# A change to a kernel

A Trainium2 kernel in raw Bass. Each change is traced through the code before it is run; then its result is given, and at the end why.

## The inputs

From the reference program:

~~~python
D_MODEL = 1024
BATCH = 1
SEQ = 512
DEPTH = 1
CHUNK = 64
EPS = 1e-6
ADA_PARTS = 6
M_HEADS = 4
M_HEAD_DIM = 256
M_WIDTH = M_HEADS * M_HEAD_DIM
CONV_WIDTH = 4
F_BIAS_LO = 3.0
F_BIAS_HI = 6.0
D_HEADS = 4
D_QK_DIM = 128
D_V_DIM = 2 * D_QK_DIM
D_QK_WIDTH = D_HEADS * 2 * D_QK_DIM
D_V_WIDTH = D_HEADS * D_V_DIM
Q_BLOCK = 128
IN_WIDTH = 2 * M_WIDTH + M_WIDTH + M_WIDTH + 2 * M_HEADS + 2 * D_QK_WIDTH + D_V_WIDTH + 2 * D_MODEL
P_HEADS = 8
N_KEYS = 128
N_EXPERTS = N_KEYS * N_KEYS
P_TOPK = 16
P_QUERY_DIM = 256
P_HALF = P_QUERY_DIM // 2
P_TOKEN_BLOCK = 128
kernel_name = "hybrid_mlstm_diffattn_peer_block"
_drawn_inputs = setup_inputs
def setup_inputs(seed: int = 0) -> dict:
    key = jax.random.key(seed)
    ks = jax.random.split(key, 26)
    f32 = jnp.float32
    def nrm(k, shape, scale):
        return jax.random.normal(k, shape, f32) * scale
    def gain(k, width):
        return 1.0 + nrm(k, (DEPTH, width), 0.05)
    f_bias = jnp.linspace(F_BIAS_LO, F_BIAS_HI, M_HEADS, dtype=f32)
    b_if = jnp.concatenate([nrm(ks[9], (DEPTH, M_HEADS), 0.1),
                            f_bias + nrm(ks[10], (DEPTH, M_HEADS), 0.1)], axis=-1)
    return {
        "x": nrm(ks[0], (BATCH, SEQ, D_MODEL), 1.0),
        "c": nrm(ks[1], (BATCH, D_MODEL), 1.0),
        "w_ada": nrm(ks[2], (DEPTH, D_MODEL, ADA_PARTS * D_MODEL), 0.5 * D_MODEL ** -0.5),
        "b_ada": nrm(ks[3], (DEPTH, ADA_PARTS * D_MODEL), 0.01),
        "g_pre_mix": gain(ks[4], D_MODEL),
        "g_post_mix": gain(ks[5], D_MODEL),
        "g_pre_ffn": gain(ks[6], D_MODEL),
        "g_post_ffn": gain(ks[7], D_MODEL),
        "w_in": nrm(ks[8], (DEPTH, D_MODEL, IN_WIDTH), D_MODEL ** -0.5),
        "b_if": b_if,
        "conv_w": nrm(ks[11], (DEPTH, CONV_WIDTH, 2 * M_WIDTH), CONV_WIDTH ** -0.5),
        "conv_b": nrm(ks[12], (DEPTH, 2 * M_WIDTH), 0.01),
        "m_head_gain": gain(ks[13], M_WIDTH),
        "lam_q1": nrm(ks[14], (DEPTH, D_QK_DIM), 0.1),
        "lam_k1": nrm(ks[15], (DEPTH, D_QK_DIM), 0.1),
        "lam_q2": nrm(ks[16], (DEPTH, D_QK_DIM), 0.1),
        "lam_k2": nrm(ks[17], (DEPTH, D_QK_DIM), 0.1),
        "d_head_gain": gain(ks[18], D_V_WIDTH),
        "w_br_m": nrm(ks[19], (DEPTH, M_WIDTH, D_MODEL), M_WIDTH ** -0.5),
        "w_br_d": nrm(ks[20], (DEPTH, D_V_WIDTH, D_MODEL), D_V_WIDTH ** -0.5),
        "w_out": nrm(ks[21], (DEPTH, D_MODEL, D_MODEL), D_MODEL ** -0.5),
        "w_query": nrm(ks[22], (DEPTH, D_MODEL, P_HEADS * P_QUERY_DIM), D_MODEL ** -0.5),
        "sub_keys": nrm(ks[23], (DEPTH, P_HEADS, 2, N_KEYS, P_HALF), P_HALF ** -0.5),
        "expert_u": nrm(ks[24], (DEPTH, N_EXPERTS, D_MODEL), D_MODEL ** -0.5),
        "expert_v": nrm(ks[25], (DEPTH, N_EXPERTS, D_MODEL), (P_HEADS * P_TOPK) ** -0.5),
    }
def setup_inputs(seed=0):
    import zlib
    import numpy as np
    out = dict(_drawn_inputs(seed))
    spreads = {}
    factors = {'g_post_ffn': 4.135, 'conv_b': 7.845}
    for name, (base, spread) in spreads.items():
        noise = np.random.default_rng([zlib.crc32(name.encode()), seed]).standard_normal(out[name].shape)
        drawn = base * np.exp(spread * noise) if base else spread * noise
        out[name] = jnp.asarray(drawn.astype(out[name].dtype))
    for name, factor in factors.items():
        out[name] = (out[name] * factor).astype(out[name].dtype)
    return out
~~~

## The kernel

This version passes the check below. Parts that the changes do not touch are left out, as marked.

~~~python
import math
from contextlib import ExitStack
import numpy as np
import concourse.bass as bass
# ... lines 5 to 10 stand in the diff
AX_X = mybir.AxisListType.X
P = 128
D = 1024
T = 512
KD = D // P
NT = T // P
EPS = 1e-6
HEADS = 4
DH = 256
DQK = 128
CHUNK = 64
CONV = 4
PH = 8
NK = 128
TOPK = 16
HALVES = 2
GC = 256
LAM_INIT = 0.8 - 0.6 * math.exp(-0.3 * 0)
NEG = -3.0e38
C_QK, C_MV, C_MO, C_IF = 0, 2 * D, 3 * D, 4 * D
C_DQ = C_IF + 2 * HEADS
C_DV, C_GM, C_GD = C_DQ + 2 * D, C_DQ + 3 * D, C_DQ + 4 * D
R_BADA, R_GPREMIX, R_GPOSTMIX, R_GPREFFN, R_GPOSTFFN, R_CONVB, R_C, NROWS_A = 0, 48, 56, 64, 72, 80, 96, 104
R_CONVW, R_MGAIN, R_DGAIN, NROWS_B = 0, 64, 72, 80
def wait(eng, sem, value):
    if isinstance(value, int) and value <= 0:
        return
    eng.wait_ge(sem, value)
def pairs(eng, count, peel, peel_last=False):
    first, end = int(peel), count - int(peel_last)
    if peel:
        yield 0
    if end == first + 1:
# ... lines 44 to 47 left out
    if peel_last and count > first:
        yield count - 1
# ... lines 50 to 52 left out
class Alloc:
# ... lines 54 to 61 left out
    def sb(self, name, shape, dt=F32):
        return self.stack.enter_context(self.nc.sbuf_tensor(f"{self.tag}_{name}", shape, dt))
    def ps(self, name, shape, dt=F32):
        return self.stack.enter_context(self.nc.psum_tensor(f"{self.tag}_{name}", shape, dt))
# ... lines 66 to 89 left out
def head_block(nc, con, slots, A, x_src, hi, lo):
    pairs_of, by_pe = [(p, KD // 2 + p) for p in range(KD // 2)], (0, 1, 2, 3)
    order = [g for pair in pairs_of for g in pair]
    with Alloc(nc, "head") as al:
# ... lines 94 to 100 left out
        row = [al.sb(f"row{i}", [1, GC]) for i in range(2)]
# ... lines 102 to 110 left out
        rows_in, rows_b_in, consts, cols_ready, silu_ready = map(
# ... lines 112 to 116 left out
        acc_step, summed_up, ada_done, scale_done, lam_in, lam_prod, lam_sum, lam_exp, lam_done = map(
            al.sem, ("acc_step", "summed_up", "ada_done", "scale_done", "lam_in", "lam_prod", "lam_sum", "lam_exp",
                     "lam_done"))
        summed, meaned, powed, normed, turned, modded, hi_done, lo_done, row_done, row_kept = map(
# ... lines 121 to 126 left out
        def _(sp):
# ... lines 128 to 148 left out
            for half, sems in enumerate(([landed[g] for g in order[-2:]], late)):
                ks = slice(half * KD // 2, (half + 1) * KD // 2)
# ... lines 151 to 155 left out
        def _(pool):
# ... lines 157 to 160 left out
            pool.iota(con.iota[:], pattern=[[1, P]], base=0, channel_multiplier=0,
# ... lines 162 to 165 left out
            pool.affine_select(out=con.sel[:], in_=con.sel[:], compare_op=ALU.is_equal, fill=0.0, base=0,
# ... lines 167 to 170 left out
        def _(pe):
# ... lines 172 to 185 left out
            def turn_columns(g):
                if g in by_pe:
                    i = in_turn.index(g)
                    pe.wait_ge(row_kept, i + 1)
                    src, one, inner = row[i % 2], con.ones[0:1, 0:1], slice(0, 1)
                else:
                    i = vec.index(g)
                    pe.wait_ge(acc_step, KD * (i + 1))
                    src, one, inner = acc[i % 2], con.ones[:, 0:1], slice(0, P)
# ... lines 195 to 222 left out
        def _(act):
# ... lines 224 to 231 left out
            for p, pair in enumerate(pairs_of):
                for g in pair:
                    if g in by_pe:
# ... lines 235 to 237 left out
                        act.activation(row[n_pe % 2][:], ps_row[n_pe % 2][0:1, 0:GC], ACT.Copy).then_inc(row_kept, 1)
# ... lines 239 to 251 left out
        def _(dve):
# ... lines 253 to 260 left out
            def low(k):
                dve.wait_ge(modded, k + 1)
                dve.wait_ge(hi_done, k + 1)
                dve.tensor_tensor(lo[:, k], h[:, k % HBUF], as_f32(hi[:, k]), ALU.subtract).then_inc(lo_done, 1)
            i, turned_at = 0, []
            for p, pair in enumerate(pairs_of):
# ... lines 267 to 280 left out
                ks = slice(2 * p, 2 * p + 2)
# ... lines 282 to 296 left out
            dve.scalar_tensor_tensor(out=con.lam[:], in0=esum[:, 0:1], scalar=LAM_INIT, in1=esum[:, 1:2],
                                     op0=ALU.add, op1=ALU.subtract).then_inc(lam_done, 1)
# ... lines 299 to 311 left out
def project_block(nc, tag, slots, sections, make, ada=None, following=None, split_first=False):
    with Alloc(nc, tag) as al:
        raw, landed, base = slots.raw, slots.landed, 16 * slots.loads
        whi, wlo = slots.whi, slots.wlo
        before = 0 if split_first else 1
# ... lines 317 to 320 left out
        al.freed = freed
        empty_vector, empty_scalar = make(al)
        if ada:
# ... lines 324 to 327 left out
            ada_in, acc_step, summed_up, ada_done = map(al.sem, ("ada_in", "acc_step", "summed_up", "ada_done"))
# ... lines 329 to 334 left out
        parts = [slice(k, k + 2) for k in range(0, KD, 2)]
# ... lines 336 to 362 left out
        def _(pool):
            for kind, groups, load, operand, gb, ub, per in plan:
                for it in pairs(pool, groups // 2, gb == 0):
                    for s in range(2):
# ... lines 367 to 369 left out
                        pool.tensor_tensor(wlo[s][:], raw[s][:], as_f32(whi[s][:]), ALU.subtract).then_inc(w_lo, 1)
            if following:
                pool.wait_ge(w_hi, g0 + 1 - before)
                pool.tensor_tensor(wlo[0][:], raw[0][:], as_f32(whi[0][:]), ALU.subtract).then_inc(w_lo, 1)
        @block.tensor
        def _(pe):
            for kind, groups, load, operand, gb, ub, per in plan:
                for it in pairs(pe, groups // 2, gb == 0):
                    for s in range(2):
# ... lines 379 to 382 left out
                        for c in range(per):
# ... lines 384 to 386 left out
                            for k in range(KD):
# ... lines 388 to 392 left out
                                if kind != "N":
                                    cs = slice(c * P, (c + 1) * P)
# ... lines 395 to 397 left out
                                else:
                                    ts = slice(c * P, (c + 1) * P)
# ... lines 400 to 432 left out
        def _(dve):
            if split_first:
                dve.wait_ge(landed[0], base + 16)
            for n, part in enumerate(parts if split_first else ()):
# ... lines 437 to 439 left out
                dve.tensor_tensor(wlo[0][:, part], raw[0][:, part], as_f32(whi[0][:, part]),
                                  ALU.subtract).then_inc(lo_sem, 1)
# ... lines 442 to 461 left out
class Aside:
    GROUPS, UNITS = 4, 8
    def __init__(self, al, slots, load, hT, dst, bank):
# ... lines 465 to 468 left out
        self.hi_done, self.lo_done, self.unit_done, self.unit_kept = map(
# ... lines 470 to 475 left out
    def split_hi(self, act, g, part):
        ks = slice(part * KD // 2, (part + 1) * KD // 2)
# ... lines 478 to 481 left out
    def split_lo(self, dve, g, part):
        ks = slice(part * KD // 2, (part + 1) * KD // 2)
        dve.wait_ge(self.hi_done, 2 * (g - 1) + part + 1)
        dve.tensor_tensor(self.wlo[g % 2][:, ks], self.slots.raw[g % 2][:, ks], as_f32(self.whi[g % 2][:, ks]),
                          ALU.subtract).then_inc(self.lo_done, 1)
    def products(self, pe, u, quarter):
        g, s, cs = u // 2, u // 2 % 2, slice(u % 2 * P, (u % 2 + 1) * P)
# ... lines 489 to 545 left out
def mlstm_block(nc, con, slots, load, hT, sg, following, qk, v, out_gate, pre, y_hi, y_lo):
# ... lines 547 to 557 left out
    with Alloc(nc, "mlstm") as al:
# ... lines 559 to 575 left out
        (act_pre, dve_pre, ones_done, cols_t, col_done, floor_done, gb_done, ex_done, ee_done, mask_done, s_done,
         pt_done, pv_done, den_done, cell_done, ss_done, ms_done, pow_done, y_done, tr_done, tmp_done, hi_done,
         lo_done) = map(al.sem, (
# ... lines 579 to 685 left out
        def _(dve):
            dve.wait_ge(act_pre, 3)
            dve.scalar_tensor_tensor(out=lf, in0=gates[:, 1], scalar=0.0, in1=logf, op0=ALU.min,
                                     op1=ALU.subtract).then_inc(dve_pre, 1)
# ... lines 690 to 693 left out
            dve.tensor_tensor(a[:], gates[:, 0], fsum[:], ALU.subtract).then_inc(dve_pre, 1)
# ... lines 695 to 697 left out
            dve.scalar_tensor_tensor(out=nm[:], in0=fsum[:], scalar=-1.0, in1=g[:], op0=ALU.mult,
                                     op1=ALU.subtract).then_inc(dve_pre, 1)
# ... lines 700 to 704 left out
            def exponents(n):
# ... lines 706 to 709 left out
                dve.tensor_scalar(ex[n % 2][:, 0:w], gb[:, h, i * P:T], a_col[:, i, h:h + 1], 0.0, ALU.subtract,
# ... lines 711 to 736 left out
            for n in range(N + LATE):
# ... lines 738 to 758 left out
                for h in behind(n, LATE):
                    for c in range(2):
                        dve.wait_ge(hi_done, 2 * h + c + 1)
                        dve.tensor_tensor(y_lo[:, 2 * h + c], tmp[:, c], as_f32(y_hi[:, 2 * h + c]),
                                          ALU.subtract).then_inc(lo_done, 1)
                for h in behind(n, 0):
                    cells(h)
def gated_branch_block(nc, tag, slots, load, y, sg, merged, following, m_hl=None, ada=None):
    def make(al):
        prod = [al.sb(f"prod{i}", [P, T]) for i in range(2)]
        added, m_hi_done, m_lo_done, sig_done = map(al.sem, ("added", "m_hi_done", "m_lo_done", "sig_done"))
        def vector(dve, units_of, units):
            for sec, it, s, c, u, bank, freed in units_of:
# ... lines 772 to 776 left out
                else:
# ... lines 778 to 784 left out
                    dve.tensor_tensor(m_hl[1][:, ch], prod[c][:], as_f32(m_hl[0][:, ch]),
                                      ALU.subtract).then_inc(m_lo_done, 1)
# ... lines 787 to 812 left out
def attention_block(nc, con, slots, load, hT, sg, following, qk, v, y_hi, y_lo):
# ... lines 814 to 823 left out
    with Alloc(nc, "attn") as al:
# ... lines 825 to 835 left out
        (s_done, masked, max_done, nb_done, p_done, rs_done, w_done, p1_done, a_done, at_done, awt_done, o_done,
         ss_done, ms_done, pow_done, y_done, tr_done, hi_done, lo_done) = map(al.sem, (
# ... lines 838 to 923 left out
        def _(dve):
# ... lines 925 to 935 left out
            def weights(n):
# ... lines 937 to 945 left out
                dve.scalar_tensor_tensor(out=aw[:, 0:w], in0=p[n % 2][0][:, 0:w], scalar=rs[n % 2][:, 0:1],
                                         in1=p1w[:, 0:w], op0=ALU.mult, op1=ALU.subtract).then_inc(a_done, 1)
# ... lines 948 to 958 left out
            for n in range(N + 3):
# ... lines 960 to 969 left out
                for h, c in ended(n - 1):
                    dve.wait_ge(hi_done, 2 * h + c + 1)
                    gain = con.cols_b[:, R_DGAIN + 2 * h + c:R_DGAIN + 2 * h + c + 1]
                    dve.scalar_tensor_tensor(out=y_lo[:, 2 * h + c], in0=ps_y[:], scalar=gain,
                                             in1=as_f32(y_hi[:, 2 * h + c]), op0=ALU.mult,
                                             op1=ALU.subtract).then_inc(lo_done, 1)
# ... lines 976 to 989 left out
def middle_block(nc, con, x_src, y, x1, hi, lo):
    with Alloc(nc, "mid") as al:
# ... lines 992 to 1004 left out
        (diag_done, spread, row_done, ss_done, ms_done, pow_done, yg_done, sum_done, stored, normed, turned, modded,
         hi_done, even_lo, odd_lo) = map(al.sem, (
             "diag_done", "spread", "row_done", "ss_done", "ms_done", "pow_done", "yg_done", "sum_done", "stored",
# ... lines 1008 to 1018 left out
        def _(act):
# ... lines 1020 to 1022 left out
            def keep_row(row, k):
                act.wait_ge(spread, k + 1)
                act.activation(row[:, k % KD * P:(k % KD + 1) * P], ps[k % 2][:], ACT.Copy).then_inc(row_done, 1)
# ... lines 1026 to 1044 left out
        def _(pool):
# ... lines 1046 to 1048 left out
            for k in range(1, KD, 2):
                pool.wait_ge(hi_done, k + 1)
                pool.tensor_tensor(lo[:, k], h[:, k % HBUF], as_f32(hi[:, k]), ALU.subtract).then_inc(odd_lo, 1)
        @block.tensor
        def _(pe):
# ... lines 1054 to 1056 left out
            for k in range(2 * KD):
                pe.wait_ge(diag_done, k + 1)
                wait(pe, row_done, k - 1)
                pe.matmul(ps[k % 2][:], con.ones[:], diag[k % 2][:], start=True, stop=True).then_inc(spread, 1)
# ... lines 1061 to 1071 left out
        def _(dve):
            def diagonal(col, k):
                wait(dve, spread, k - 1)
# ... lines 1075 to 1098 left out
            for k in range(KD):
                dve.wait_ge(modded, k + 1)
                dve.tensor_copy(hi[:, k], h[:, k % HBUF]).then_inc(hi_done, 1)
                if k % 2 == 0:
                    dve.wait_ge(hi_done, k + 1)
                    dve.tensor_tensor(lo[:, k], h[:, k % HBUF], as_f32(hi[:, k]), ALU.subtract).then_inc(even_lo, 1)
class Consts:
    def __init__(self, al):
        self.ident, self.ones = al.sb("ident", [P, P]), al.sb("ones", [P, P])
        self.iota, self.pow_half = al.sb("iota", [P, P]), al.sb("pow_half", [P, 8])
# ... lines 1109 to 1117 left out
def mixer(nc, con, slots, A, hT, x1):
    x, w = A["x"].rearrange("b s d -> (b s) d"), A["w_in"][0]
    w_br_m, w_br_d = w_group(A["w_br_m"][0], 0), w_group(A["w_br_d"][0], 0)
    with Alloc(nc, "mix") as al:
        merged, sg = al.sb("merged", [P, KD, T]), al.sb("sg", [P, KD, T])
        with Alloc(nc, "pre") as ap:
            out_gate, pre = merged, ap.sb("pre", [P, HEADS, T])
            with Alloc(nc, "m_in") as ai:
                qk, v = ai.sb("qk", [P, 2 * KD, T]), ai.sb("v", [P, NT, HEADS, DH + 1])
# ... lines 1127 to 1133 left out
        with Alloc(nc, "d_in") as ai:
            qk, v = ai.sb("qk", [P, 2 * KD, T]), ai.sb("v", [P, NT, HEADS, DH + 1])
# ... lines 1136 to 1157 left out
U_RING, R_STEPS, G_STEPS, G_TOK = 4, 12, 16, 8
TD = T - P
ND = TD // P
SLOTS = PH * TOPK
ROWS = 4
NEXP = NK
class Routing:
    def __init__(self, ai, store):
        flat = store.rearrange("p a b -> p (a b)")
        self.taken = 0
        def part(shape, dt=F32):
            size = shape[0] * shape[1]
# ... lines 1170 to 1173 left out
            return ap.rearrange("p (a b) -> p a b", b=shape[1])
        self.top = [part([HC, TOPK]) for t in range(NT)]
        self.ix = [part([HC, TOPK], U32) for t in range(NT)]
        self.sc = [part([NT * HALVES, NK]) for i in range(2)]
        self.struck = part([NT * HALVES, NK])
        self.kept, self.found, self.searched = map(ai.sem, ("kept", "found", "searched"))
    def search(self, dve, h, piece):
        sc, struck, lo8, hi8 = self.sc[h % 2], self.struck, slice(0, 8), slice(8, 16)
# ... lines 1182 to 1210 left out
def query_block(nc, con, slots, ring, A, hT, qry, keys, rt, uhi, ulo, cut_hi, cut_lo):
    with Alloc(nc, "query") as al:
# ... lines 1213 to 1215 left out
        keys_t = al.sb("keys_t", [P, HC, NK])
        bank = [al.ps(f"bank{i}", [P, T]) for i in range(4)]
        ps = [al.ps(f"ps{i}", [P, 4, NK]) for i in range(4)]
        freed = [al.sem(f"freed{i}") for i in range(4)]
        keys_in, w_hi, w_lo, units, turned, keys_kept, scored = map(al.sem, (
# ... lines 1221 to 1224 left out
        def _(sp):
            for i in range(2):
                half = A["sub_keys"][0][i * PH // 2:(i + 1) * PH // 2]
                sp.dma_start(keys[i], half.rearrange("h c n d -> n (h c) d")).then_inc(keys_in, 16)
# ... lines 1229 to 1235 left out
        def _(pool):
            for g in range(1, PH):
                pool.wait_ge(w_hi, g)
                pool.tensor_tensor(wlo[g % 2][:], raw[g % 2][:], as_f32(whi[g % 2][:]), ALU.subtract).then_inc(w_lo, 1)
        @block.tensor
        def _(pe):
            def group(g):
# ... lines 1243 to 1245 left out
                for c in range(2):
                    b = (2 * g + c) % 4
                    wait(pe, freed[b], g // 2)
                    cs, i = slice(c * P, (c + 1) * P), 0
# ... lines 1250 to 1266 left out
            for q in range(4):
                for m in range(4):
                    mm = pe.transpose(ps[q][:, m, :], keys[q // 2][:, 4 * (q % 2) + m, :], con.ident[:])
# ... lines 1270 to 1277 left out
        def _(act):
# ... lines 1279 to 1284 left out
            for g in range(PH):
# ... lines 1286 to 1295 left out
                if g == PH - 2:
                    act.wait_ge(ring.u_in[0], 16)
                    act.activation(uhi[0][:], ring.tile[0].rearrange("p (k n) -> p k n", k=KD), ACT.Copy).then_inc(cut_hi, 1)
            keep_scores(PH - 1)
        @block.vector
        def _(dve):
# ... lines 1302 to 1308 left out
            dve.tensor_tensor(ulo[0][:], ring.tile[0].rearrange("p (k n) -> p k n", k=KD), as_f32(uhi[0][:]),
                              ALU.subtract).then_inc(cut_lo, 1)
class Gathered:
    def __init__(self, al):
# ... lines 1313 to 1317 left out
        self.idx_done, self.dot_done, self.raw_done, self.coef_done, self.acc_done = map(
# ... lines 1319 to 1343 left out
            dve.tensor_scalar(self.acc[:], v, self.coef[:, 0:1], None, ALU.mult).then_inc(self.acc_done, 1)
        else:
            dve.wait_ge(self.acc_done, r)
            dve.scalar_tensor_tensor(out=self.acc[:], in0=v, scalar=self.coef[:, r:r + 1], in1=self.acc[:],
                                     op0=ALU.mult, op1=ALU.add).then_inc(self.acc_done, 1)
PAIR_BLOCKS = (0, 0, 1, 16), (16, 1, 4, 8), (40, 4, 8, 4), (56, 8, 16, 1)
PAIRS = 64
N_SEARCH = LATE_HEADS * PIECES
N_ROUTE = N_SEARCH + NT * R_STEPS
N_MID, N_HOT = 4, TD // G_TOK
N_HOT0 = N_ROUTE + N_MID
N_TAIL = NEXP - N_HOT0 - N_HOT
LAST_FLUSH = [N_HOT0 + N_HOT + 4 * (i + 1) for i in range(4)]
def slots_of_steps():
    inside = [[] for n in range(NEXP)]
    r = 0
    for n in range(N_SEARCH + R_STEPS + 4, NEXP):
        if (n < N_ROUTE and n % 4 == 0) or N_ROUTE <= n < N_HOT0 or (N_HOT0 <= n < N_HOT0 + N_HOT and n % 2 == 0) or (n >= N_HOT0 + N_HOT and n % 4 != 3):
            inside[n].append(r)
            r += 1
    outside = [[] for n in range(NEXP)]
    left, over = SLOTS - r, NEXP - 8
    for n in range(over):
        if (n + 1) * left // over > n * left // over:
            outside[n].append(r)
            r += 1
    assert r == SLOTS
    return inside, outside
IN_AT, OUT_AT = slots_of_steps()
RING = U_RING
G_RUN = 4 * 8 * G_TOK
def experts_block(nc, con, ring, hot, hot_all, stage, early, got, rt, A, hT, acts, gmat, x1, dst, vhi, vlo, cut_hi, cut_lo):
    u = A["expert_u"]
# ... lines 1377 to 1383 stand in the diff
            ap = spare[:, taken[0]:taken[0] + size]
            taken[0] += size
            if dt != F32:
                ap = ap.bitcast(dt)
            return ap.rearrange("p (a b) -> p a b", b=shape[1])
        cand, cand2 = part([PH, PAIRS]), part([PH, PAIRS])
        pick = [part([SLOTS, TOPK]) for c in range(2)]
        ixf = [part([HC, TOPK]) for i in range(2)]
        best, bpos, eg, ge = part([PH, TOPK]), part([PH, TOPK], U32), part([PH, TOPK]), part([PH, TOPK])
        shifted = [part([PH, TOPK], U32) for i in range(3)]
# ... lines 1394 to 1400 stand in the diff
        kept, ranked, picked = [al.sem(f"kept{i}") for i in range(4)], al.sem("ranked"), al.sem("picked")
# ... lines 1402 to 1411 stand in the diff
        x = al.sb("x", [P, NT, D])
        v, vexp, v_in = ring.tile, A["expert_v"][0], ring.v_in
# ... lines 1414 to 1419 stand in the diff
        (vhi_done, vlo_done, wt_done, whi_done, wlo_done, used, x_in, ss_done, chain_done, pow_done, yg_done, dve_sum,
         pool_sum, stored, ss0_done, ms0_done, pow0_done, y0_done, sum0_done) = map(al.sem, (
             "vhi_done", "vlo_done", "wt_done", "whi_done", "wlo_done", "used", "x_in", "ss_done", "chain_done",
             "pow_done", "yg_done", "dve_sum", "pool_sum", "stored", "ss0_done", "ms0_done", "pow0_done", "y0_done",
             "sum0_done"))
        END = NEXP - 7
        block = al.block()
        assert N_TAIL > 0 and N_TAIL % 4 == 0
        STAGES, RANKS = 10, 9
        @block.sync
        def _(sp):
            def every(n):
                if n >= 4:
                    sp.wait_ge(lo_done, n - 3)
                    sp.dma_start(raw[n % U_RING], u[n * P:(n + 1) * P, :]).then_inc(landed[n % U_RING], 16)
                    sp.wait_ge(gelu_done, n - 3)
                    sp.dma_start(acts[(n - 4) * P:(n - 3) * P, :], act_t[n % 4][:]).then_inc(kept[n % 4], 16)
            def gates(gi, q):
                if q >= 12:
                    flush(gi, 0, q - 12)
                if 4 <= q < 8 and gi > 0:
                    flush(gi - 1, 1, q - 4)
            def flush(gi, h, piece):
                rows, some = slice(piece * NK // 4, (piece + 1) * NK // 4), slice(piece * NK // 16, (piece + 1) * NK // 16)
                sp.wait_ge(staged, 2 * (G_STEPS * gi + 8 * h + 8))
                sp.dma_start(gmat[some, 2 * gi + h].rearrange("g j x -> j g x"),
                             stage[h][:, rows, :].rearrange("p (g i) t -> p g (i t)", i=4)).then_inc(flushed[h], 16)
            for n in range(NEXP):
                every(n)
                if N_HOT0 <= n < N_HOT0 + N_HOT:
                    gates((n - N_HOT0) // G_STEPS, (n - N_HOT0) % G_STEPS)
                elif n in LAST_FLUSH:
                    flush(N_HOT // G_STEPS - 1, 1, LAST_FLUSH.index(n))
            sp.wait_ge(g_done, 2 * N_HOT)
            for h in range(2):
                sp.wait_ge(flushed[h], 64 * (N_HOT // G_STEPS))
            sp.dma_start(g4[0], gmat[0].rearrange("b j x -> j b x")).then_inc(g_in[0], 16)
            for n in range(NEXP, NEXP + 4):
                m, rows = n - NEXP, slice((n - NEXP) * P, (n - NEXP + 1) * P)
# ... lines 1459 to 1463 left out
                sp.dma_start(acts[(n - 4) * P:(n - 3) * P, :], act_t[n % 4][:]).then_inc(kept[n % 4], 16)
            for i in range(4):
                sp.wait_ge(kept[i], 16 * NEXP // 4)
            sp.dma_start(g4[1], gmat[1].rearrange("b j x -> j b x")).then_inc(g_in[1], 16)
            for n in range(RING, NEXP):
                s, rows = n % RING, slice(n * P, (n + 1) * P)
# ... lines 1470 to 1473 left out
                if s == RING - 1 and n + 1 < NEXP:
                    k = (n + 1) // RING
                    sp.dma_start(g4[k % 2], gmat[k].rearrange("b j x -> j b x")).then_inc(g_in[k % 2], 16)
                if n == NEXP // 2:
                    for t in range(NT):
                        sp.dma_start(x[:, t], x1[t * P:(t + 1) * P, :]).then_inc(x_in, 16)
            sp.wait_ge(sum0_done, 1)
            sp.dma_start(dst[0:P, :], x[:, 0]).then_inc(stored, 16)
            for t in range(ND):
                sp.wait_ge(dve_sum, t + 1)
                sp.wait_ge(pool_sum, t + 1)
                sp.dma_start(dst[(t + 1) * P:(t + 2) * P, :], x[:, t + 1]).then_inc(stored, 16)
            sp.wait_ge(stored, 16 * NT)
        @block.tensor
        def _(pe):
            def every(n, s):
                pe.wait_ge(lo_done, n + 1)
                wait(pe, gelu_done, n - 1)
                i = 0
                for k in range(KD):
                    for a, m in ((uhi, hT[0]), (uhi, hT[1]), (ulo, hT[0])):
                        mm = pe.matmul(ps_u[s % 2][:, 0:TD], a[s % 2][:, k, :], m[:, k, P:T], start=(i == 0),
                                       stop=(i == 3 * KD - 1))
                        i += 1
                mm.then_inc(u_done, 1)
            def turn_slots(tt):
                pe.wait_ge(keys_done, 2 * tt + 2)
                pe.wait_ge(chosen, STAGES * (tt + 1))
                wait(pe, slots_done, tt - 1)
                for i, src in enumerate((key[0], key[1], gate[tt % 2])):
                    mm = pe.transpose(ps_g[0][:, i, :], flat(src), con.ident[:])
                mm.then_inc(slots_t, 1)
            def gates(gi, q):
                m = G_STEPS * gi + q
                pe.wait_ge(hot_done, m + 1)
# ... lines 1509 to 1516 stand in the diff
                if n in (N_SEARCH + 2 * R_STEPS + 1, N_SEARCH + 3 * R_STEPS + 1):
                    turn_slots((n - N_SEARCH) // R_STEPS - 1)
            turn_slots(NT - 1)
            pe.wait_ge(slots_done, ND)
            for gi in pairs(pe, N_HOT // G_STEPS, True):
                for q in range(G_STEPS):
                    every(N_HOT0 + G_STEPS * gi + q, q)
                    gates(gi, q)
            for it in pairs(pe, N_TAIL // 4, False, True):
                for s in range(4):
                    every(N_HOT0 + N_HOT + 4 * it + s, s)
            for it in pairs(pe, NEXP // RING, True, True):
                for s in range(RING):
                    n = RING * it + s
                    first, last = isinstance(n, int) and n == 0, isinstance(n, int) and n == NEXP - 1
                    pe.wait_ge(vlo_done, n + 1)
                    pe.wait_ge(wlo_done, n + 1)
                    for t in range(ND):
                        ts = slice(t * P, (t + 1) * P)
                        for i, (w, m) in enumerate(((whi, vhi), (whi, vlo), (wlo, vhi))):
                            for h in range(2):
                                mm = pe.matmul(out[t][h][:], w[s][:, ts], m[s][:, h * 512:(h + 1) * 512],
                                               start=(first and i == 0), stop=(last and i == 2))
                    mm.then_inc(used, 1)
        @block.scalar
        def _(act):
            def cut(n):
                act.wait_ge(landed[n % U_RING], 16 * (n // U_RING + 1))
                wait(act, u_done, n - 1)
                act.activation(uhi[n % 2][:], cut_of[n % U_RING], ACT.Copy).then_inc(hi_done, 1)
            def every(n):
                if n < NEXP - 1:
# ... lines 1549 to 1554 left out
                act.activation(act_t[n % 4][:], ps_u[n % 2][:, 0:TD], ACT.Gelu).then_inc(gelu_done, 1)
            def gates(gi, q):
                m = G_STEPS * gi + q
                for b in range(2):
                    act.wait_ge(g_done, 2 * m + b + 1)
                    if q % 8 == 0 and b == 0:
                        wait(act, flushed[q // 8], 64 * gi)
                    t0 = (q % 8) * G_TOK + 4 * b
                    act.activation(stage[q // 8][:, :, t0:t0 + 4], ps_g[b].rearrange("p t i -> p i t"),
                                   ACT.Copy).then_inc(staged, 1)
# ... lines 1565 to 1573 left out
            for n in range(NEXP):
                s = n % RING
                act.wait_ge(v_in[s], 16 * (n // RING + 1))
                wait(act, used, n - RING + 1)
# ... lines 1578 to 1608 left out
        def _(dve):
            def cut(n):
                dve.wait_ge(hi_done, n + 1)
                dve.tensor_tensor(ulo[n % 2][:], cut_of[n % U_RING], as_f32(uhi[n % 2][:]), ALU.subtract).then_inc(lo_done, 1)
            def at(tt, k):
                dve.wait_ge(chosen, STAGES * tt + k)
            def top8(out, src, tt, k, count):
                for x in range(count):
# ... lines 1617 to 1619 left out
            def where(out, vals, src, tt, k, count):
                for x in range(count):
# ... lines 1622 to 1624 left out
            def strike(out, vals, src, tt, k, count):
                for x in range(count):
# ... lines 1627 to 1629 left out
            lo8, hi8 = slice(0, 8), slice(8, 16)
            c_of, c2_of = (lambda x: cand[:, x, :]), (lambda x: cand2[:, x, :])
            def route(tt, s):
                if s == 0:
# ... lines 1634 to 1638 left out
                    for at0, a0, a1, b1 in PAIR_BLOCKS:
                        shape = [P, PH, a1 - a0, b1]
                        op = dve.tensor_tensor(
                            cand[:, :, at0:at0 + (a1 - a0) * b1].rearrange("p h (a b) -> p h a b", b=b1),
                            t4[:, :, 0, a0:a1].unsqueeze(3).to_broadcast(shape),
                            t4[:, :, 1, 0:b1].unsqueeze(2).to_broadcast(shape), ALU.add)
# ... lines 1645 to 1651 left out
                elif s == 3:
                    top8(lambda x: best[:, x, hi8], c2_of, tt, 6, PH)
                    wait(dve, exp_done, tt)
                    dve.tensor_tensor(eg, best, best[:, :, 0:1].to_broadcast([P, PH, TOPK]),
                                      ALU.subtract).then_inc(sub_done, 1)
                elif s == 4:
                    where(lambda x: bpos[:, x, hi8], lambda x: best[:, x, hi8], c2_of, tt, 7, PH)
                    dve.wait_ge(exp_done, tt + 1)
                    dve.tensor_reduce(gsum[:], ge, AX_X, ALU.add).then_inc(chosen, 1)
                    at(tt, 8)
                    dve.reciprocal(ginv[:], gsum[:]).then_inc(sum_inv, 1)
                    dve.wait_ge(sum_inv, tt + 1)
                    dve.tensor_tensor(gate0 if tt == 0 else gate[tt % 2], ge,
                                      ginv[:].unsqueeze(2).to_broadcast([P, PH, TOPK]), ALU.mult).then_inc(chosen, 1)
                elif s == 5:
                    pair_ranks(tt)
                elif s in (6, 8):
                    c = (s - 6) // 2
                    at(tt, 10)
                    opts = con.iota[:, 0:TOPK].unsqueeze(1).to_broadcast([P, SLOTS, TOPK])
                    mine = flat(rank[c]).unsqueeze(2).to_broadcast([P, SLOTS, TOPK])
                    dve.tensor_tensor(pick[c], mine, opts, ALU.is_equal).then_inc(is_rank, 1)
                elif s in (7, 9):
                    c = (s - 7) // 2
                    dve.wait_ge(is_rank, HALVES * tt + c + 1)
                    p4 = pick[c].rearrange("p (h k) a -> p h k a", h=PH)
                    nums = ixf[tt % 2].rearrange("p (h c) k -> p h c k", c=2)[:, :, c, :].unsqueeze(2).to_broadcast(
                        [P, PH, TOPK, TOPK])
                    dve.tensor_tensor(p4, p4, nums, ALU.mult).then_inc(picked, 1)
                else:
# ... lines 1682 to 1687 left out
                    dve.tensor_reduce(flat(key[c]), pick[c], AX_X, ALU.add).then_inc(keys_done, 1)
                    if tt == 0 and c == 1:
                        dve.wait_ge(keys_done, 2)
                        dve.scalar_tensor_tensor(out=got.idx[:], in0=flat(key[0]), scalar=float(NK), in1=flat(key[1]),
                                                 op0=ALU.mult, op1=ALU.add).then_inc(got.idx_done, 1)
            def pair_ranks(tt):
                def done(k):
                    dve.wait_ge(ranked, RANKS * tt + k)
                for n, bits in enumerate((4, 3, 2)):
                    op = dve.tensor_single_scalar(shifted[n], bpos, bits, ALU.logical_shift_right)
                op.then_inc(ranked, 1)
                done(1)
                dve.scalar_tensor_tensor(out=rank[0], in0=shifted[1], scalar=-1.0, in1=shifted[0], op0=ALU.add,
                                         op1=ALU.max).then_inc(ranked, 1)
                done(2)
                dve.scalar_tensor_tensor(out=rank[0], in0=shifted[2], scalar=-6.0, in1=rank[0], op0=ALU.add,
                                         op1=ALU.max).then_inc(ranked, 1)
                done(3)
                dve.scalar_tensor_tensor(out=rank[0], in0=bpos, scalar=-48.0, in1=rank[0], op0=ALU.add,
                                         op1=ALU.max).then_inc(ranked, 1)
                done(4)
                dve.tensor_scalar(rank[1], rank[0], 1.0, 8.0, ALU.add, ALU.mult).then_inc(ranked, 1)
                dve.tensor_scalar(eg, rank[0], 6.0, None, ALU.add).then_inc(ranked, 1)
                done(6)
                dve.scalar_tensor_tensor(out=rank[1], in0=rank[0], scalar=16.0, in1=rank[1], op0=ALU.mult,
                                         op1=ALU.min).then_inc(ranked, 1)
                done(7)
                dve.scalar_tensor_tensor(out=rank[1], in0=eg, scalar=4.0, in1=rank[1], op0=ALU.mult,
                                         op1=ALU.min).then_inc(ranked, 1)
                done(8)
                dve.scalar_tensor_tensor(out=rank[1], in0=rank[0], scalar=48.0, in1=rank[1], op0=ALU.add,
                                         op1=ALU.min).then_inc(ranked, 1)
                done(9)
# ... lines 1721 to 1741 stand in the diff
                if n < NEXP - 1:
                    cut(n + 1)
                if n < N_SEARCH:
                    rt.search(dve, PH - LATE_HEADS + n // PIECES, n % PIECES)
                elif n < N_ROUTE:
                    route((n - N_SEARCH) // R_STEPS, (n - N_SEARCH) % R_STEPS)
                for r in IN_AT[n - 1] if n else []:
                    got.add(dve, r)
                for r in IN_AT[n]:
                    got.dot(dve, r, con.h0[:])
            dve.wait_ge(flushed[1], 64 * (N_HOT // G_STEPS))
            for n in range(NEXP):
                s = n % RING
                dve.wait_ge(a_in[s], 16 * (n // RING + 1))
                dve.wait_ge(g_in[n // RING % 2], 16 * (n // RING // 2 + 1))
                wait(dve, wlo_done, n - 1)
                blocks = lambda ap: ap.rearrange("p (b t) -> p b t", t=8 * G_TOK)
                dve.tensor_tensor(blocks(wt[n % 2][:]), blocks(a[s]), g4[n // RING % 2][:, :, s * 64:(s + 1) * 64],
                                  ALU.mult).then_inc(wt_done, 1)
                dve.wait_ge(vhi_done, n + 1)
                dve.tensor_tensor(vlo[s][:], v[s], as_f32(vhi[s][:]), ALU.subtract).then_inc(vlo_done, 1)
                dve.wait_ge(whi_done, n + 1)
                dve.tensor_tensor(wlo[s][:], wt[n % 2][:], as_f32(whi[s][:]), ALU.subtract).then_inc(wlo_done, 1)
                for r in OUT_AT[n - 1] if n else IN_AT[NEXP - 1]:
                    got.add(dve, r)
                for r in OUT_AT[n]:
                    got.dot(dve, r, con.h0[:])
                if n == END + 1:
                    dve.wait_ge(ss0_done, 1)
                    dve.tensor_scalar(ms0[:], ss0[:], 1.0 / D, EPS, ALU.mult, ALU.add).then_inc(ms0_done, 1)
                if n == END + 2:
                    dve.wait_ge(pow0_done, 1)
# ... lines 1774 to 1779 left out
                    dve.tensor_tensor(x[:, 0], x[:, 0], got.acc[:], ALU.add).then_inc(sum0_done, 1)
            dve.wait_ge(ss_done, 2 * ND)
            ss3 = ss[:].rearrange("p (t h) -> p t h", h=2)
            dve.tensor_tensor(ssum[:].unsqueeze(2), ss3[:, :, 0:1], ss3[:, :, 1:2], ALU.add).then_inc(chain_done, 1)
            dve.wait_ge(chain_done, 1)
            dve.tensor_scalar(ms[:], ssum[:], 1.0 / D, EPS, ALU.mult, ALU.add).then_inc(chain_done, 1)
            dve.wait_ge(pow_done, 1)
            for m in range(2 * ND):
                t, half = m // 2, slice(m % 2 * 512, (m % 2 + 1) * 512)
                if m % 2:
                    wait(dve, pool_sum, t - 1)
                dve.scalar_tensor_tensor(out=yg[m % 4][:], in0=out[t][m % 2][:], scalar=rstd[:, t:t + 1],
                                         in1=con.row_b[:, half], op0=ALU.mult, op1=ALU.mult).then_inc(yg_done, 1)
                if m % 2 == 0:
                    dve.wait_ge(yg_done, m + 1)
                    dve.tensor_tensor(x[:, t + 1, half], x[:, t + 1, half], yg[m % 4][:], ALU.add).then_inc(dve_sum, 1)
def experts(nc, con, slots, ring, A, hT, x1, acts, gmat, out):
    with Alloc(nc, "over_s") as av:
        stage1 = av.sb("stage1", [P, NK, 8 * G_TOK])
    with Alloc(nc, "over_v") as av:
        vhi, vlo = [[av.sb(f"{n}{i}", [P, D], F32R) for i in range(RING)] for n in ("vhi", "vlo")]
    with Alloc(nc, "experts") as al:
        al.sb("rounded", [P, 8 * D])
        cut_hi, cut_lo = al.sem("cut_hi"), al.sem("cut_lo")
        hot_all = al.sb("hot", [P, 4 * G_TOK * NK])[:]
        hot = [hot_all[:, i * G_TOK * NK:(i + 1) * G_TOK * NK].rearrange("p (t n) -> p t n", n=NK) for i in range(4)]
        got = Gathered(al)
        with Alloc(nc, "in") as ai:
            stage = [ai.sb("stage0", [P, NK, 8 * G_TOK])]
            rt = Routing(al, stage[0][:])
            uhi, ulo = [[ai.sb(f"{n}{i}", [P, KD, P], F32R) for i in range(2)] for n in ("uhi", "ulo")]
            qry = got.rows[:].rearrange("p a n -> p (a n)").rearrange("p (c t) -> p c t", t=T)
            query_block(nc, con, slots, ring, A, hT, qry, hot[0:2], rt, uhi, ulo, cut_hi, cut_lo)
# ... lines 1813 to 1819 stand in the diff
    Alloc.sems = []
    x1 = nc.dram_tensor("x1_scratch", (T, D), F32, kind="Internal").ap()
    acts = nc.dram_tensor("act_scratch", (NK * NK, TD), F32, kind="Internal").ap()
    gmat = nc.dram_tensor("gate_scratch", (NK // 4, TD // (8 * G_TOK), NK, G_RUN), F32, kind="Internal").ap()
    with Alloc(nc, "con") as al:
        con = Consts(al)
        hT = al.sb("h_hi", [P, KD, T], F32R), al.sb("h_lo", [P, KD, T], F32R)
        slots = Slots(al)
        with Alloc(nc, "weights") as aw:
            slots.rounded(aw)
            head_block(nc, con, slots, A, A["x"].rearrange("b s d -> (b s) d"), *hT)
            mixer(nc, con, slots, A, hT, x1)
        ring = Ring(al, slots)
        experts(nc, con, slots, ring, A, hT, x1, acts, gmat, out.rearrange("b s d -> (b s) d"))
NAMES = ["x", "c", "w_ada", "b_ada", "g_pre_mix", "g_post_mix", "g_pre_ffn", "g_post_ffn", "w_in", "b_if", "conv_w",
         "conv_b", "m_head_gain", "lam_q1", "lam_k1", "lam_q2", "lam_k2", "d_head_gain", "w_br_m", "w_br_d", "w_out",
         "w_query", "sub_keys", "expert_u", "expert_v"]
def kernel(**inputs):
    import concourse.bacc as bacc
    from concourse.bass_utils import run_bass_kernel_spmd
    nc = bacc.Bacc("TRN2", target_bir_lowering=False, num_devices=1)
    arrays, views = {}, {}
    for name in NAMES:
        a = np.asarray(inputs[name])
        if name == "expert_u":
            a = a.reshape(NK, NK, KD, P).transpose(0, 3, 2, 1).reshape(NK * P, KD * NK)
        if name == "w_ada":
            a = a.reshape(KD, P, -1, GC).transpose(2, 1, 0, 3).reshape(-1, P, KD * GC)
        a = np.ascontiguousarray(a)
        arrays[f"in_{name}"] = a
        views[name] = nc.dram_tensor(f"in_{name}", a.shape, mybir.dt.from_np(a.dtype), kind="ExternalInput").ap()
    rows = np.ascontiguousarray(np.asarray(inputs["expert_u"])[0])
    arrays["in_expert_rows"] = rows
    views["expert_rows"] = nc.dram_tensor("in_expert_rows", rows.shape, mybir.dt.from_np(rows.dtype),
                                          kind="ExternalInput").ap()
    out = nc.dram_tensor("out", inputs["x"].shape, F32, kind="ExternalOutput").ap()
# ... lines 1856 to 1858 left out
~~~

## The check

Each version is built for the chip and then run in the instruction-level simulator with its race detector on. The run must end, and the outputs must be finite and agree with the reference within bounds. A version can fail by a data race, a semaphore race, a deadlock, NaN or inf, wrong values, a read of memory that it has not written, or a refusal by the build. The simulator fills memory that was never written with NaN and refuses most reads of bytes that still belong to an earlier tile.

## Change 1, to the kernel above

~~~diff
--- before.py
+++ after.py
@@ -5,6 +5,7 @@
 from concourse import mybir
 F32 = mybir.dt.float32
 F32R = mybir.dt.float32r
+BF16 = mybir.dt.bfloat16
 U32 = mybir.dt.uint32
 ALU = mybir.AluOpType
 ACT = mybir.ActivationFunctionType
@@ -1377,7 +1378,7 @@
     with Alloc(nc, "xin") as al:
         raw, landed = ring.tile, ring.u_in
         cut_of = [x.rearrange("p (k n) -> p k n", k=KD) for x in raw]
-        uhi, ulo, act_t, slot, gsum, ginv = early
+        uhi, ulo, act_t, slot, gsum, ginv, more = early
         spare, taken = stage[1][:].rearrange("p a b -> p (a b)"), [0]
         def part(shape, dt=F32):
             size = shape[0] * shape[1]
@@ -1394,7 +1395,10 @@
         rank, key, gate = [[part([PH, TOPK]) for c in range(2)] for n in range(3)]
         gate0 = got.gate[:].rearrange("p (h k) -> p h k", h=PH)
         flat = lambda ap: ap.rearrange("p h k -> p (h k)")
-        hot_j, hot_i = hot[0:2], hot[2:4]
+        eighths = lambda ap: ap.rearrange("p (n t) -> p n t", t=G_TOK)
+        halves_of = lambda ap, count: [eighths(ap.bitcast(BF16)[:, i * G_TOK * NK:(i + 1) * G_TOK * NK]) for i in range(count)]
+        made = halves_of(hot_all, 8)
+        hot_j, hot_i = made[0:2], [made[2 + 3 * i:5 + 3 * i] for i in range(2)]
         ps_u = [al.ps(f"ps_u{i}", [P, 512]) for i in range(2)]
         out = [[al.ps(f"out{t}{h}", [P, 512]) for h in range(2)] for t in range(ND)]
         ps_g = [out[ND - 1][b][:].rearrange("p (k n) -> p k n", n=NK) for b in range(2)]
@@ -1402,10 +1406,10 @@
         flushed = [al.sem(f"flushed{i}") for i in range(2)]
         hi_done, lo_done = cut_hi, cut_lo
         (u_done, gelu_done, chosen, exp_done, sub_done, pool_step, keys_done,
-         slots_t, slots_done, hot_done, g_done, staged, sum_inv, is_rank, is_row) = map(al.sem, (
+         slots_t, slots_done, hot_done, g_done, staged, sum_inv, is_rank, is_row, spread, cut16) = map(al.sem, (
              "u_done", "gelu_done", "chosen", "exp_done", "sub_done",
              "pool_step", "keys_done", "slots_t", "slots_done", "hot_done", "g_done", "staged", "sum_inv", "is_rank",
-             "is_row"))
+             "is_row", "spread", "cut16"))
         whi, wlo = [[al.sb(f"{n}{i}", [P, TD], F32R) for i in range(RING)] for n in ("whi", "wlo")]
         wt, yg = [al.sb(f"wt{i}", [P, TD]) for i in range(2)], [al.sb(f"yg{i}", [P, 512]) for i in range(4)]
         junk, rest = al.sb("junk", [P, D]), al.sb("rest", [P, 5 * 256])
@@ -1414,6 +1418,9 @@
         a_in, g_in = [al.sem(f"a_in{i}") for i in range(RING)], [al.sem(f"g_in{i}") for i in range(2)]
         blocks_of_g = lambda ap: ap.rearrange("p (b x) -> p b x", x=G_RUN)
         g4 = [blocks_of_g(hot_all[:, 0:RING * TD]), blocks_of_g(al.sb("g4", [P, RING * TD])[:])]
+        keys8 = eighths(more[:])
+        slot16 = [slot[n // 2][:].bitcast(BF16)[:, n % 2 * TD:(n % 2 + 1) * TD] for n in range(5)]
+        left = slot[2][:, TD // 2:TD // 2 + P]
         a = [hot_all[:, (RING + i) * TD:(RING + i + 1) * TD] for i in range(RING)]
         ss, ssum, ms, rstd = [al.sb(n, [P, 2 * ND if n == "ss" else ND]) for n in ("ss", "ssum", "ms", "rstd")]
         ss0, ms0, rstd0 = [al.sb(n, [P, 1]) for n in ("ss0", "ms0", "rstd0")]
@@ -1509,8 +1516,9 @@
                 for b in range(2):
                     wait(pe, staged, 2 * m + b - 1)
                     for k in range(4):
-                        mm = pe.matmul(ps_g[b][:, k, :], hot_j[q % 2][:, 4 * b + k, :], hot_i[q % 2][:, 4 * b + k, :],
-                                       start=True, stop=True)
+                        for x in range(3):
+                            mm = pe.matmul(ps_g[b][:, k, :], hot_j[q % 2][:, :, 4 * b + k], hot_i[q % 2][x][:, :, 4 * b + k],
+                                           start=(x == 0), stop=(x == 2))
                     mm.then_inc(g_done, 1)
             for n in range(N_HOT0):
                 every(n, n)
@@ -1721,21 +1729,32 @@
                 dve.tensor_tensor(rank[1], bpos, rank[1], ALU.subtract).then_inc(chosen, 1)
             def copy_slots(tt):
                 dve.wait_ge(slots_t, tt)
+                some = slice((tt - 1) * P, tt * P)
                 for i in range(3):
-                    op = dve.tensor_copy(slot[i][:, (tt - 1) * P:tt * P], ps_g[0][:, i, :])
-                op.then_inc(slots_done, 1)
+                    op = dve.tensor_copy(slot16[i][:, some], ps_g[0][:, i, :])
+                op.then_inc(cut16, 1)
+                dve.wait_ge(cut16, 3 * (tt - 1) + 1)
+                dve.tensor_tensor(left, ps_g[0][:, 2, :], slot16[2][:, some], ALU.subtract).then_inc(cut16, 1)
+                dve.wait_ge(cut16, 3 * (tt - 1) + 2)
+                dve.tensor_copy(slot16[3][:, some], left).then_inc(cut16, 1)
+                dve.wait_ge(cut16, 3 * (tt - 1) + 3)
+                dve.tensor_tensor(slot16[4][:, some], left, slot16[3][:, some], ALU.subtract).then_inc(slots_done, 1)
             def gates(m):
                 wait(dve, g_done, 2 * (m - 1))
-                shape = [P, G_TOK, NK]
-                keys = con.iota[:].unsqueeze(1).to_broadcast(shape)
-                i_s, j_s, g_s = [slot[x][:, m * G_TOK:(m + 1) * G_TOK].unsqueeze(2).to_broadcast(shape) for x in range(3)]
-                dve.tensor_tensor(hot_i[m % 2], keys, i_s, ALU.is_equal).then_inc(is_row, 1)
-                dve.tensor_tensor(hot_j[m % 2], keys, j_s, ALU.is_equal)
+                i_s, j_s, *g_s = [slot16[x][:, m * G_TOK:(m + 1) * G_TOK].unsqueeze(1).to_broadcast([P, NK, G_TOK])
+                                  for x in range(5)]
+                row = hot_i[m % 2][0]
+                dve.tensor_tensor(row, keys8, i_s, ALU.is_equal).then_inc(is_row, 1)
+                dve.tensor_tensor(hot_j[m % 2], keys8, j_s, ALU.is_equal)
                 dve.wait_ge(is_row, m + 1)
-                dve.tensor_tensor(hot_i[m % 2], hot_i[m % 2], g_s, ALU.mult).then_inc(hot_done, 1)
+                for x in (1, 2, 0):
+                    op = dve.tensor_tensor(hot_i[m % 2][x], row, g_s[x], ALU.mult)
+                op.then_inc(hot_done, 1)
+            dve.tensor_copy(keys8, con.iota[:].unsqueeze(2).to_broadcast([P, NK, G_TOK])).then_inc(spread, 1)
             for n in range(NEXP):
                 if n == N_HOT0:
                     copy_slots(NT - 1)
+                    dve.wait_ge(spread, 1)
                     dve.wait_ge(slots_done, ND)
                 if N_HOT0 <= n < N_HOT0 + N_HOT:
                     gates(n - N_HOT0)
@@ -1813,7 +1832,7 @@
             stage.append(stage1)
             act_t, slot = [[ai.sb(f"{n}{i}", [P, TD]) for i in range(c)] for n, c in (("act", 4), ("slot", 3))]
             gsum, ginv = ai.sb("gsum", [P, PH]), ai.sb("ginv", [P, PH])
-            early = uhi, ulo, act_t, slot, gsum, ginv
+            early = uhi, ulo, act_t, slot, gsum, ginv, ai.sb("keys8", [P, G_TOK * NK], BF16)
         experts_block(nc, con, ring, hot, hot_all, stage, early, got, rt, A, hT, acts, gmat, x1, out, vhi, vlo, cut_hi,
                       cut_lo)
 def build_program(nc, A, out):
~~~

### Trace

1. Hunks in order.
 - A `BF16` name is added.
 - `early` unpacks a seventh item, `more`.
 - `hot_all` is viewed as eight bf16 buffers `made`; `hot_j` takes two, `hot_i` two lists of three.
 - Semaphores `spread` and `cut16` are added.
 - `keys8` is a view of `more`, `slot16` is five bf16 views of `slot`, and `left` is an fp32 view of `slot[2]`.
 - PE `gates` issues three matmuls per `k` into `ps_g[b]`, from strided operands.
 - DVE `copy_slots` and `gates` are rewritten, and a copy fills `keys8` before the loop.
 - `experts` allocates `keys8`, `[P, G_TOK * NK]` bf16, in scope "in".

2. Bytes of the hot views. `hot_all` is 4*8*128 = 4096 fp32, 16384 bytes per partition, so 8192 bf16. Eight buffers of 1024 fill it exactly. `made[0:2]` is `hot_j`; `made[2:5]` and `made[5:8]` are `hot_i[0]` and `hot_i[1]`. No two overlap.

3. Bytes of the slot views. Each `slot` tile is 384 fp32, hence 768 bf16. `slot16[0]` and `[1]` halve `slot[0]`, `[2]` and `[3]` halve `slot[1]`, and `[4]` is the first half of `slot[2]`, fp32 words 0 to 191. Does `left` meet `slot16[4]`? It is words 192 to 319 of 384. It starts just past and stays in the tile.

4. `copy_slots`, tt = 1, 2, 3. Three copies read `ps_g[0]` and the last raises `cut16`; the subtract raises it and the copy to `slot16[3]` raises it, three per call. For tt = 1 the waits are 1, 2, 3; for tt = 2 they are 4, 5, 6; for tt = 3 they are 7, 8, 9. All incrementers and waiters are on DVE in program order, so no other increment meets a wait. Each read-after-write (`slot16[2]` to `left`, `left` to `slot16[3]`, `slot16[3]` to the last subtract) has its semaphore; the Trainium skill, on the Vector engine, says the drain alone would not make these safe.

5. Does PE overwrite `ps_g[0]` while the new subtract still reads it? `turn_slots(tt)` has `wait(pe, slots_done, tt - 1)`, and `slots_done` now rises on the final subtract, two waits after the last PSUM read. That closes it. Only one input of that subtract is in PSUM, and its output is SBUF.

6. `keys8` first write and read. `dve.tensor_copy(keys8, con.iota[:].unsqueeze(2)...)` fills [P, 128, 8] before the loop, and `dve.wait_ge(spread, 1)` stands before the first `gates`. The read is covered.

7. Do other tiles share the bytes of `keys8`? Scope "in" closes before `experts_block`, so "xin" is laid over it. Order in "in": `stage0` 32 KiB, `uhi`/`ulo` 16, `act_t` 6, `slot` 4.5, `gsum` and `ginv` tiny, then `keys8` near 58.6 to 60.6 KiB. "xin" holds `whi`/`wlo` 12, `wt` 3, `yg` 8, `junk` 4, `rest` 5, `x` 16, `g4` 6, then tiny columns: about 54.3 KiB. With stack placement `keys8` lies beyond the end of "xin". Before that, `query_block` placed its tiles after `ulo`, possibly on these bytes. Its block ends before this one; the lines of `Alloc.block` are left out, and so is whatever orders neighbouring blocks.

8. DVE `gates`. m = 0: no wait; `row = hot_i[0][0]` and `hot_j[0]` are written, `is_row` must reach 1, then `hot_i[0][1]`, `hot_i[0][2]`, and last `row` in place raises `hot_done`. Could the in-place product spoil the others? The order (1, 2, 0) makes `row` the last one overwritten. m = 20: `g_done` at least 38 means the PE finished m = 18, the previous user of buffer set 0. m = 47: `g_done` at least 92 means m = 45 finished. One `hot_done` per step remains, matching `pe.wait_ge(hot_done, m + 1)`, and it sits on the last of the five writes.

9. PE `gates`. Stationary `hot_j[q % 2][:, :, 4*b+k]` is [P, 128] with an element step of 8; so is the moving operand. Both are bf16, partition dim first. The output is 128 fp32 columns in one bank. Does a later `start=True` damage an earlier column group? Per the Trainium skill's PSUM page, the first matmul clears the bank's written bits but not the data. Groups run one after another: for k = 1, x = 0 clears, x = 1 and 2 add to its own columns, and k = 0 was already complete. `mm.then_inc(g_done, 1)` falls on k = 3, x = 2, so counts stay two per m; `staged` still protects the bank.

10. Values. Indices 0 to 127 are exact in bf16, so `is_equal` is exact. The gate is split into three bf16 parts, each the rounding of what remains, about 24 bits together. Products with a one-hot 0 or 1 are exact and PSUM adds in fp32. The orientation (stationary j, moving i, contraction over slots) is as before, and broadcasts [P, 8] to [P, 128, 8] agree with `eighths`.

11. Later use of `hot_all`. The sync engine waits `g_done` at 2 * 48 = 96 before loading `g4[0]` over words 0 to 1535. All hot reads by PE are complete then, and every DVE write precedes `hot_done`, hence `g_done`.

12. Names and operands. `for x` loops in both `gates` functions are local and do not touch the tensor `x`; `slot` has no other visible reader. The mixed subtract reads fp32 and bf16 SBUF or PSUM operands, which VectorE converts on load. The only allocation growth is 2 KiB; the total cannot be formed because several allocations are left out.

13. Forecast. The riskiest access is the in-place product on `row`: the order (1, 2, 0) overwrites it last, and the `is_row` wait covers the products' reads of the compare's result. The remaining risks are the extra 2 KiB and the ordering of the first `keys8` write after the query block, neither of which a printed line contradicts. The version is expected to pass.

Verdict before the run: it passes the check (chance of passing: 77 in 100).

### Result

The version passed the check. It also gave the right result on a Trainium2 chip.

## Why change 1 passed

A near version read memory that it had not written, or went out of bounds:

~~~text
RuntimeError: Attempt to read data for sbuf tensor xin_g4 (id: 183) accessed memory that's potentially conflicting with
  - in_act2 (line 64, 
~~~

From that version to this one:

~~~diff
--- before.py
+++ after.py
@@ -1379,5 +1379,5 @@
         raw, landed = ring.tile, ring.u_in
         cut_of = [x.rearrange("p (k n) -> p k n", k=KD) for x in raw]
-        uhi, ulo, act_t, slot, gsum, ginv = early
+        uhi, ulo, act_t, slot, gsum, ginv, more = early
         spare, taken = stage[1][:].rearrange("p a b -> p (a b)"), [0]
         def part(shape, dt=F32):
@@ -1418,7 +1418,6 @@
         a_in, g_in = [al.sem(f"a_in{i}") for i in range(RING)], [al.sem(f"g_in{i}") for i in range(2)]
         blocks_of_g = lambda ap: ap.rearrange("p (b x) -> p b x", x=G_RUN)
-        g4_own = al.sb("g4", [P, RING * TD])[:]
-        g4 = [blocks_of_g(hot_all[:, 0:RING * TD]), blocks_of_g(g4_own)]
-        *row, keys8 = halves_of(g4_own, 3)
+        g4 = [blocks_of_g(hot_all[:, 0:RING * TD]), blocks_of_g(al.sb("g4", [P, RING * TD])[:])]
+        keys8 = eighths(more[:])
         slot16 = [slot[n // 2][:].bitcast(BF16)[:, n % 2 * TD:(n % 2 + 1) * TD] for n in range(5)]
         left = slot[2][:, TD // 2:TD // 2 + P]
@@ -1745,9 +1744,10 @@
                 i_s, j_s, *g_s = [slot16[x][:, m * G_TOK:(m + 1) * G_TOK].unsqueeze(1).to_broadcast([P, NK, G_TOK])
                                   for x in range(5)]
-                dve.tensor_tensor(row[m % 2], keys8, i_s, ALU.is_equal).then_inc(is_row, 1)
+                row = hot_i[m % 2][0]
+                dve.tensor_tensor(row, keys8, i_s, ALU.is_equal).then_inc(is_row, 1)
                 dve.tensor_tensor(hot_j[m % 2], keys8, j_s, ALU.is_equal)
                 dve.wait_ge(is_row, m + 1)
-                for x in range(3):
-                    op = dve.tensor_tensor(hot_i[m % 2][x], row[m % 2], g_s[x], ALU.mult)
+                for x in (1, 2, 0):
+                    op = dve.tensor_tensor(hot_i[m % 2][x], row, g_s[x], ALU.mult)
                 op.then_inc(hot_done, 1)
             dve.tensor_copy(keys8, con.iota[:].unsqueeze(2).to_broadcast([P, NK, G_TOK])).then_inc(spread, 1)
@@ -1833,5 +1833,5 @@
             act_t, slot = [[ai.sb(f"{n}{i}", [P, TD]) for i in range(c)] for n, c in (("act", 4), ("slot", 3))]
             gsum, ginv = ai.sb("gsum", [P, PH]), ai.sb("ginv", [P, PH])
-            early = uhi, ulo, act_t, slot, gsum, ginv
+            early = uhi, ulo, act_t, slot, gsum, ginv, ai.sb("keys8", [P, G_TOK * NK], BF16)
         experts_block(nc, con, ring, hot, hot_all, stage, early, got, rt, A, hT, acts, gmat, x1, out, vhi, vlo, cut_hi,
                       cut_lo)
~~~

The easiest place to break was the home of `keys8` and of the product buffer `row`. Scope "xin" is laid over "in", whose `act_t` tiles are still written and stored through the whole search and gate phase.

In "in", `stage0` takes 32 KiB, `uhi` and `ulo` 16, so by printed sizes and stack placement the four 1.5 KiB act tiles fill 48 to 54 KiB. In "xin", `whi`, `wlo`, `wt`, `yg`, `junk`, `rest` and `x` take 48, so `g4` also fills 48 to 54.

The near version wrote `*row, keys8 = halves_of(g4_own, 3)`: the rows at 48 to 52 and `keys8` at 52 to 54, across act2 (51 to 52.5). The message names `xin_g4` against `in_act2`; the reading instruction is not named, likely a compare of `keys8` or a product of `row`.

Here `ai.sb("keys8", ...)` gives `keys8` its own bytes at about 58.6 to 60.6 KiB, past the roughly 54 KiB of "xin". `row` lies in `hot_all`, where the order `(1, 2, 0)` overwrites it last. `g4[1]` itself is loaded only after `sp.wait_ge(kept[i], 16 * NEXP // 4)`, when the act tiles have been stored. The deciding rule, one live owner per byte, is the stated check and the message.

The trace in hindsight. Step 7 decided it: it placed `keys8` beyond the end of "xin", clear of the kind of overlap that the near version's message reports for `xin_g4`. Step 8 looked at the other moved buffer, `row`, which the order `(1, 2, 0)` overwrites last. Recounted: 58.6 to 60.6 KiB against about 54.3, the `g_done` waits 38 and 92, the `cut16` waits 1 to 9, and `left` at words 192 to 319 all hold.

Step 7 rested on assumed stack placement and on the unprinted `Alloc.block`; step 12 could not form the space total. The passing run settles the doubt about the first `keys8` write after the query block and the 2 KiB of growth. Step 13 ranked the in-place product above the placement of `keys8`, though the near version failed on placement.

To carry over. When a change borrows a later scope's tile as scratch for an earlier phase, add up both scopes' offsets and check that the earlier scope's tiles on those bytes are no longer in use. When an in-place product replaces a separate buffer, check that the source is overwritten last.
